# A change to a kernel

A Trainium2 kernel in raw Bass. Each change is traced through the code before it is run; then its result is given, and at the end why.

## The inputs

From the reference program:

~~~python
D_MODEL = 1024
BATCH = 1
SEQ = 256
DEPTH = 2
DEC_BATCH = 8
DEC_SEQ = 1
PAST_LEN = 2048
PAGE_SIZE = 128
F32 = jnp.float32
EPS = 1e-6
CHUNK = 128
N_EVEN = (DEPTH + 1) // 2
N_ODD = DEPTH // 2
D_FF = 2816
SSD_D_INNER = 2 * D_MODEL
SSD_HEAD_DIM = 64
SSD_HEADS = SSD_D_INNER // SSD_HEAD_DIM
SSD_GROUPS = 4
SSD_D_STATE = 128
SSD_CONV = 4
SSD_CONV_CH = SSD_D_INNER + 2 * SSD_GROUPS * SSD_D_STATE
RET_HEADS = 4
RET_QK = D_MODEL
RET_V = 2 * D_MODEL
RET_DK = RET_QK // RET_HEADS
RET_DV = RET_V // RET_HEADS
ROPE_BASE = 10000.0
AB_SIZES = (SSD_D_INNER, SSD_CONV_CH, SSD_HEADS, RET_QK, RET_QK, RET_V, RET_V)
IN_AB = sum(AB_SIZES)
M_HEADS = 4
M_QK = D_MODEL // 2
M_V = D_MODEL
M_DK = M_QK // M_HEADS
M_DV = M_V // M_HEADS
C_SIZES = (M_QK, M_QK, M_V, M_HEADS, M_HEADS, M_V)
IN_C = sum(C_SIZES)
MEM_LEN = 256
X_HEADS = 4
X_HEAD_DIM = D_MODEL // X_HEADS
kernel_name = 'hybrid_ssd_retention_mlstm_macaron_step'
~~~

The reference program's inputs, by name, type and shape:

~~~text
x_prompt: float32 [1, 256, 1024]
x_sample: float32 [8, 1, 1024]
cache_mem_k: float32 [2, 8, 256, 4, 256]
cache_mem_v: float32 [2, 8, 256, 4, 256]
state_conv: float32 [1, 8, 3, 3072]
state_ssm: float32 [1, 8, 32, 64, 128]
state_ret: float32 [1, 8, 4, 256, 512]
state_mlstm_c: float32 [1, 8, 4, 128, 256]
state_mlstm_n: float32 [1, 8, 4, 128]
state_mlstm_m: float32 [1, 8, 4]
mem_prompt: float32 [1, 256, 1024]
norm_ffn1: float32 [2, 1024]
w_ffn1_in: float32 [2, 1024, 5632]
w_ffn1_out: float32 [2, 2816, 1024]
norm_mix: float32 [2, 1024]
w_in_ab: float32 [1, 1024, 11296]
ssd_conv_w: float32 [1, 4, 3072]
ssd_conv_b: float32 [1, 3072]
ssd_dt_bias: float32 [1, 32]
ssd_a_log: float32 [1, 32]
ssd_d: float32 [1, 32]
ssd_norm: float32 [1, 2048]
w_out_ab: float32 [1, 4096, 1024]
w_in_c: float32 [1, 1024, 3080]
mlstm_i_bias: float32 [1, 4]
mlstm_f_bias: float32 [1, 4]
mlstm_norm: float32 [1, 1024]
w_out_c: float32 [1, 1024, 1024]
norm_xattn: float32 [2, 1024]
norm_mem: float32 [2, 1024]
w_xq: float32 [2, 1024, 1024]
w_xkv: float32 [2, 1024, 2048]
w_xo: float32 [2, 1024, 1024]
norm_ffn2: float32 [2, 1024]
w_ffn2_in: float32 [2, 1024, 5632]
w_ffn2_out: float32 [2, 2816, 1024]
norm_final: float32 [1024]
~~~

## The kernel

This version passes the check below. Parts that the changes do not touch are left out, as marked.

~~~python
from contextlib import ExitStack
import numpy as np
import concourse.bass as bass
from concourse import mybir
F32 = mybir.dt.float32
F32R = mybir.dt.float32r
ALU = mybir.AluOpType
ACT = mybir.ActivationFunctionType
AX = mybir.AxisListType.X
P = 128
D = 1024
KD = D // P
NP = 256
NS = 8
T = NP + NS
FF = 2816
KF = FF // P
EPS = 1e-6
# ... lines 19 to 22 left out
RH, RDK, RDV = 4, 256, 512
# ... lines 24 to 28 left out
def build(nc, A, O):
    with ExitStack() as ctx:
# ... lines 31 to 33 left out
        def place(name, shape, dt=F32, at=None):
            n = int(np.prod(shape[1:])) * 4
            if at is None:
                at = top[0]
                top[0] += (n + 31) // 32 * 32
            return nc.alloc_sbuf_tensor_at(name, shape, dt, offset=at)
# ... lines 40 to 47 left out
        ones = place("ones", [P, P])
# ... lines 49 to 66 left out
        xt = place("xt", [P, 3, T])
# ... lines 68 to 70 left out
        acc = place("acc", [P, 2, T], at=gate_at)
        rstd1 = place("rstd1", [P, 1, T])
        REG = top[0]
        psum = ctx.enter_context(nc.psum_tensor("psum", [P, 8, 512], F32))
# ... lines 75 to 93 left out
        acc_done = sem_of("acc_done")
        xss_done = sem_of("xss_done")
# ... lines 96 to 98 left out
        tpa = sem_of("tpa")
# ... lines 100 to 102 left out
        stored = {"sp": sem_of("stored_sp"), "pool": sem_of("stored_pool")}
# ... lines 104 to 106 left out
        stores = {"sp": 0, "pool": 0}
        tot = dict(nx=0, xq=0, xacc=0, chunk=0, use=0, ffn=0, gate=0, stores=0, sq=0, grp=0, app=0, xt=0, tp=0)
        def link(eng, which, ins):
            count[which] += 1
            ins.then_inc(order[which], 1)
            eng.wait_ge(order[which], count[which])
        def store(eng, which, out, src):
            stores[which] += 16
            eng.dma_start(out, src).then_inc(stored[which], 16)
        stages = []
        class Stage:
            def sp(S, e): pass
            def pe(S, e): pass
            def act(S, e): pass
            def dve(S, e): pass
            def pool(S, e): pass
        def walk(eng, n, fn, last=0, first=0):
# ... lines 124 to 142 left out
        class Linear(Stage):
            def __init__(S, W, n, kt, tiles, parts, rhs, ready=None, act=None, dve=None, cpu=1, cols=T, turned=False, per=0, kwise=None, pool=None, hooks=None, early=False, ahead=None, straight=False, mid=None, kready=None, late=False):
# ... lines 145 to 163 left out
            def sp(S, e):
# ... lines 165 to 181 left out
            def pe(S, e):
                if S.ready:
                    S.ready(e)
                def mul(i, r):
                    c, half, par = S.c0 + r, r % S.cpu, (S.use0 + r // S.cpu) % 2
                    in_halves = isinstance(i, int) and c == 0
                    e.wait_ge(*((first_half, 2) if in_halves else (lo_done, i * 4 + (c + 1))))
                    if half == 0:
                        e.wait_ge(bank_free, i * (4 // S.cpu) + (S.use0 + r // S.cpu + 1))
# ... lines 191 to 210 left out
                    for t in range(S.tiles):
                        out = psum[:, 2 * par + t, 0:S.cols]
                        for k in range(S.kt):
                            kk = k if isinstance(S.rhs, list) else half * S.kt + k
                            first, final = half == 0 and k == 0, half == S.cpu - 1 and k == S.kt - 1
                            if S.turned:
# ... lines 217 to 219 left out
                                m = e.matmul(out, al, wh[:, k, :], start=False, stop=final)
                            else:
# ... lines 222 to 224 left out
                                m = e.matmul(out, b, hi[:, kk, 0:S.cols], start=False, stop=final)
# ... lines 226 to 230 left out
                walk(e, S.n, mul, first=max([0 if S.kwise is None else 1] + [l + 1 for l in (*S.hooks, *S.ahead, *S.mid)]))
            def evict(S, e, fn, which, i, r):
                if fn is None or r % S.cpu != S.cpu - 1:
                    return
                e.wait_ge(chunk_done, i * 4 + (S.c0 + r + SLOTS + 1))
                u = r // S.cpu
                fn(e, i * (4 // S.cpu) + u, (S.use0 + u) % 2, i * (4 // S.cpu) + (S.use0 + u))
            def both(S, e, split, fn, which):
# ... lines 239 to 250 left out
                walk(e, S.n, step, last=min(S.n, LEAD), first=S.n - min(S.n, LEAD) if S.straight else min(S.n - min(S.n, LEAD), max([0] + [l + 1 for l in (*S.hooks, *S.ahead, *S.mid)])))
# ... lines 252 to 271 left out
            def dve(S, e):
                S.base = count["lin"]
                S.both(e, Linear.split_lo, S.edve, "dve")
                count["lin"] = S.base + S.per * (S.n // S.cpu)
# ... lines 276 to 307 left out
        def residual(W, n, kt, tiles, parts, rhs, scale, gcol, ready=None, cpu=1, hooks=None, by_token=False, kwise=None, final=None, kready=None):
# ... lines 309 to 321 left out
            def act(e, l, par, use):
                if final:
                    e.wait_ge(bank_free, use + 3)
                    final(l)
# ... lines 326 to 330 left out
            def dve(e, l, par, use):
                ps = psum[:, 2 * par:2 * par + tiles, 0:T]
                xs = x[:, l * tiles:(l + 1) * tiles, :]
                if by_token:
                    part = ht[:, par:par + 1, :]
                    link(e, "dve", e.scalar_tensor_tensor(out=part, in0=ps, scalar=scale, in1=rstd1[:, :, :], op0=ALU.mult, op1=ALU.mult))
                    e.tensor_tensor(xs, xs, part, ALU.add).then_inc(bank_free, 1)
                else:
                    e.scalar_tensor_tensor(out=xs, in0=ps, scalar=scale, in1=xs, op0=ALU.mult, op1=ALU.add).then_inc(bank_free, 1)
# ... lines 340 to 344 left out
            def pool(S, e):
                e.wait_ge(bank_free, u0 + 2)
                e.memset(acc[:, :, :], 0.0).then_inc(acc_done, 1)
                def add(i, r):
                    if r % cpu != cpu - 1:
                        return
                    u = r // cpu
                    l = i * (4 // cpu) + u
                    par = (S.use0 + u) % 2
                    at = slice(0, 2) if tiles == 2 else slice(par, par + 1)
                    e.wait_ge(bank_free, i * (4 // cpu) + (S.use0 + u + 3))
                    e.wait_ge(acc_done, l + (a0 + 1))
                    xs = x[:, bass.ds(l * tiles, tiles), :]
# ... lines 358 to 364 stand in the diff
                e.tensor_scalar(dst[:, bass.ds(l * 2, 2), :], psum[:, 2 * par:2 * par + 2, 0:n], scale, None,
                                ALU.mult).then_inc(bank_free, 1)
            return dve
        rstd_two = rstd1[:, :, :].to_broadcast([P, 2, T])
        def scaled_out(dst, scale=1.0):
            def dve(e, l, par, use):
                e.scalar_tensor_tensor(out=dst[:, bass.ds(l * 2, 2), :], in0=psum[:, 2 * par:2 * par + 2, 0:T], scalar=scale, in1=rstd_two,
                                       op0=ALU.mult, op1=ALU.mult).then_inc(bank_free, 1)
            return dve
        class Stat(Stage):
            def __init__(S, src, groups, g, out, wait=None, n=T):
                S.src, S.groups, S.g, S.out, S.wait, S.n = src, groups, g, out, wait, n
                S.q0, S.g0 = tot["sq"], tot["grp"]
                tot["sq"] += groups * g
                tot["grp"] += groups
                stages.append(S)
            def act(S, e):
                for t in range(S.groups * S.g):
# ... lines 383 to 386 left out
                    nc.scalar.activation(sq[:, t % 2, 0:S.n], S.src[:, t, 0:S.n], ACT.Square).then_inc(sq_ready, 1)
# ... lines 388 to 391 left out
            def pe(S, e):
                for t in range(S.groups * S.g):
# ... lines 394 to 399 left out
                    e.matmul(psum[:, SSB, 0:S.n], ones[:, :], sq[:, t % 2, 0:S.n], start=t % S.g == 0,
                             stop=t % S.g == S.g - 1).then_inc(ss_done, 1)
            def dve(S, e):
                for G in range(S.groups):
                    e.wait_ge(sd_done, S.g0 + G + 1)
                    e.reciprocal(S.out[:, G, 0:S.n], S.out[:, G, 0:S.n]).then_inc(rstd_done, 1)
        class Apply(Stage):
            def __init__(S, src, groups, g, rs, gcol, hi, lo, n=T, wait=None, out=None, groups_done=None):
                S.src, S.g, S.rs, S.gcol, S.hi, S.lo, S.n, S.tiles = src, g, rs, gcol, hi, lo, n, groups * g
                S.a0, S.x0, S.rgrp, S.wait, S.out = tot["app"], tot["xt"], tot["grp"] if groups_done is None else groups_done, wait, out
                if out is None:
                    tot["app"] += S.tiles
                    tot["xt"] += S.tiles
                stages.append(S)
            def scale(S, e, t):
# ... lines 415 to 417 left out
                else:
                    if S.a0 + t >= 3:
                        e.wait_ge(xn_ready, S.a0 + t - 2)
                    dst = xt[:, (S.x0 + t) % 3, 0:S.n]
# ... lines 422 to 425 left out
            def sub(S, e, t):
                e.wait_ge(xh_done, S.a0 + t + 1)
                e.tensor_tensor(S.lo[:, t, 0:S.n], xt[:, (S.x0 + t) % 3, 0:S.n], S.hi[:, t, 0:S.n].bitcast(F32),
                                ALU.subtract).then_inc(xn_ready, 1)
            def dve(S, e):
# ... lines 431 to 433 left out
                for t in range(S.tiles):
                    ins = S.scale(e, t)
                    if S.out is not None:
                        link(e, "dve", ins)
# ... lines 438 to 443 left out
            def act(S, e):
                if S.out is not None:
                    return
                for t in range(S.tiles):
                    e.wait_ge(xt_done, S.x0 + t + 1)
                    nc.scalar.activation(S.hi[:, t, 0:S.n], xt[:, (S.x0 + t) % 3, 0:S.n], ACT.Copy).then_inc(xh_done, 1)
# ... lines 450 to 452 left out
        class XStat(Stage):
            def __init__(S):
                S.n, S.acc = tot["nx"], tot["xacc"]
                stages.append(S)
            def pe(S, e):
                e.wait_ge(acc_done, S.acc)
                e.matmul(psum[:, 5, 0:T], ones[:, :], acc[:, 0, :], start=True, stop=False)
                e.matmul(psum[:, 5, 0:T], ones[:, :], acc[:, 1, :], start=False, stop=True).then_inc(xss_done, 1)
            def dve(S, e):
                e.wait_ge(xsd_done, S.n)
                e.reciprocal(rstd1[:, 0, :], rstd1[:, 0, :]).then_inc(xrs_done, 1)
                e.wait_ge(xrs_done, S.n)
            def act(S, e):
                e.wait_ge(xss_done, S.n)
                nc.scalar.activation(rstd1[:, 0, :], psum[:, 5, 0:T], ACT.Sqrt, scale=1.0 / D, bias=eps).then_inc(xsd_done, 1)
# ... lines 468 to 472 left out
        class Turn(Stage):
            def __init__(S, items, ready=None, act_ready=None, dve_ready=None):
                S.items, S.ready, S.ar, S.dr = items, ready, act_ready, dve_ready
                S.n0 = tot["tp"]
                tot["tp"] += len(items)
                stages.append(S)
            def pe(S, e):
                if S.ready:
                    S.ready(e)
                for j, (pieces, _) in enumerate(S.items):
                    n = S.n0 + j
                    if n >= 2:
                        e.wait_ge(tpd if n % 2 else tpa, n // 2)
# ... lines 486 to 488 left out
            def run(S, e, par):
                if (S.ar, S.dr)[par]:
                    (S.ar, S.dr)[par](e)
                for j, (_, evict) in enumerate(S.items):
                    n = S.n0 + j
                    if n % 2 == par:
                        e.wait_ge(tp_done, n + 1)
                        evict(e, psum[:, 6 + par, :], par).then_inc(tpd if par else tpa, 1)
            def act(S, e): S.run(e, 0)
            def dve(S, e): S.run(e, 1)
# ... lines 499 to 504 left out
        def turned():
            n = tot["tp"]
            def w(e):
                e.wait_ge(tpa, (n + 1) // 2)
# ... lines 509 to 524 left out
        class Head(Stage):
            n0, a0 = tot["tp"], tot["app"]
            def sp(S, e):
                src = A["x_prompt"].rearrange("o (b p) d -> p (o b) d", p=P)
                for half in range(2):
                    c = slice(half * 512, (half + 1) * 512)
                    e.dma_start(xtok[:, :, c], src[:, :, c]).then_inc(x_in[half], 16)
            def pool(S, e):
# ... lines 533 to 536 left out
                e.memset(ones[:, :], 1.0).then_inc(ones_set, 1)
# ... lines 538 to 546 left out
            def pe(S, e):
# ... lines 548 to 553 left out
                for k0 in range(0, KD, 2):
                    n = 2 + k0 // 2
                    e.wait_ge(x_in[k0 // 4], 16)
                    e.wait_ge(tpd if n % 2 else tpa, n // 2)
# ... lines 558 to 570 left out
            def act(S, e):
# ... lines 572 to 576 left out
                half = KD * P
                e.wait_ge(tp_done, 1)
                nc.scalar.activation(g1[:, 0:16], psum[:, 6, 0:16], ACT.Copy).then_inc(tpa, 1)
                e.wait_ge(tp_done, 3)
                nc.scalar.activation(x[:, 0:2, 0:NP], psum[:, 6, :].rearrange("p (k n) -> p k n", k=2), ACT.Copy).then_inc(tpa, 1)
                e.wait_ge(tpa, 2)
# ... lines 583 to 587 left out
                nc.scalar.activation(x[:, 4:6, 0:NP], psum[:, 6, :].rearrange("p (k n) -> p k n", k=2), ACT.Copy).then_inc(tpa, 1)
                e.wait_ge(landed[0], 32)
                nc.scalar.activation(whi[:, 0, 0:half], raw[:, 0, 0:half], ACT.Copy).then_inc(first_half, 1)
                e.wait_ge(tpa, 3)
                S.high(e, 4)
                nc.scalar.activation(whi[:, 0, half:2 * half], raw[:, 0, half:2 * half], ACT.Copy).then_inc(hi_done, 1)
# ... lines 594 to 596 left out
                for b in range(2):
                    nc.scalar.activation(xsq[:, :], xtok[:, b, :], ACT.Square, accum_out=rtok[:, b:b + 1]).then_inc(tok, 1)
                    e.wait_ge(tok, b + 1)
                nc.scalar.activation(xsq[0:NS, :], xstok[:, :], ACT.Square, accum_out=rtok[0:NS, 2:3]).then_inc(tok, 1)
# ... lines 601 to 603 left out
                nc.scalar.activation(rtok[0:NS, 2:3], rtok[0:NS, 2:3], ACT.Sqrt, scale=1.0 / D, bias=cols[0:NS, 61:62]).then_inc(tok, 1)
            def dve(S, e):
                half = KD * P
# ... lines 607 to 616 left out
                e.tensor_tensor(wlo[:, 0, 0:half], raw[:, 0, 0:half], whi[:, 0, 0:half].bitcast(F32), ALU.subtract).then_inc(first_half, 1)
# ... lines 618 to 631 left out
            def pe(S, e):
                e.wait_ge(tok, 5)
                for b in range(2):
                    e.matmul(psum[:, SSB, b * P:(b + 1) * P], rtok[:, b:b + 1].to_broadcast([P, P]), ident[:, :], start=True, stop=True)
                e.matmul(psum[:, SSB, NP:T], rtok[0:NS, 2:3].to_broadcast([NS, P]), ident[0:NS, 0:NS], start=True, stop=True).then_inc(tok, 1)
        class HeadRstd(Stage):
            def dve(S, e):
                e.wait_ge(tok, 6)
                link(e, "dve", e.tensor_copy(rstd1[:, 0, :], psum[:, SSB, 0:T]))
        class Gains(Stage):
            def __init__(S):
                S.t = turned()
                stages.append(S)
            def act(S, e):
                S.t(e)
            def dve(S, e):
                S.t(e)
# ... lines 649 to 655 left out
        class Rows40(Stage):
            def __init__(S, src, dst, tiles, bank0, ready):
                S.src, S.dst, S.n, S.bank0, S.ready = src, dst, tiles // 4, bank0, ready
                S.r0 = tot["rows"]
                tot["rows"] += S.n
# ... lines 661 to 674 left out
            def dve(S, e):
                for j in range(S.n):
                    e.wait_ge(rows_hi, S.r0 + j + 1)
                    d = S.dst[32:40, j * 512:(j + 1) * 512]
                    e.tensor_tensor(d, psum[32:40, S.bank0 + j % 2, :], d.bitcast(F32), ALU.subtract).then_inc(rows_lo, 1)
# ... lines 680 to 705 left out
                def dve(S, e):
                    for q, n in kept:
                        e.wait_ge(q, n)
# ... lines 709 to 712 left out
                def pe(S, e):
                    e.wait_ge(h_ready, f0 + KF + 2)
# ... lines 715 to 748 left out
        def mixer_ab():
            W = A["w_in_ab"][0]
# ... lines 751 to 787 left out
            hist_turn = behind(lambda: Turn([([(crow[:, t * P:(t + 1) * P], 24, P, (t - t0) * 24) for t in range(t0, t0 + 12)],
                   lambda e, bank, par, t0=t0: mv(e, par, hist[:, t0:t0 + 12, :], bank[:, 0:288].rearrange("p (t q) -> p t q", t=12)))
# ... lines 790 to 803 left out
            def conv_taps(e, l, par):
                e.wait_ge(conv_own, l + 1)
                n = 0
                for j in (2, 1, 0):
                    for q in range(2):
# ... lines 809 to 813 left out
                        e.scalar_tensor_tensor(out=a, in0=(sg, ht)[par][:, q, 0:NP - d], scalar=w_conv(j, l, q),
                                               in1=a, op0=ALU.mult, op1=ALU.add).then_inc(conv_seq, 1)
# ... lines 816 to 828 left out
            class ConvSilu(Stage):
                def __init__(S, l):
                    S.l = l
# ... lines 832 to 835 left out
            class TurnX(Stage):
                def __init__(S, l):
                    S.l = l
# ... lines 839 to 851 left out
            ut_turn = [behind(lambda: Turn([([(utail[:, t, :], P, 11, (t - t0) * P) for t in range(t0, t0 + 4)],
                       lambda e, bank, par, t0=t0: mv(e, par, ctok[:, t0 * P:(t0 + 4) * P], bank[0:11, :]))], ready=at_least(conv_own, t0 // 2 + 2)))
# ... lines 854 to 865 left out
                def dve(S, e):
                    e.wait_ge(d_in, 1)
                    e.tensor_copy(cols[0:32, 40:44:2], psum[0:32, 5, 0:2])
                    e.tensor_copy(cols[:, 0:16], psum[:, 5, 2:18]).then_inc(d_in, 1)
                    e.wait_ge(d_in, 2)
            class Select(Stage):
                def dve(S, e):
                    e.tensor_tensor(sel[:, :], ident[0:40, 0:NS], ident[0:40, 32:40], ALU.add).then_inc(sel_done, 1)
                    e.tensor_tensor(sum2, ident[0:16, 0:8], ident[0:16, 8:16], ALU.add)
                    link(e, "dve", e.tensor_tensor(ones3[:, :], ident[0:96, 0:32], ident[0:96, 32:64], ALU.add))
                    e.tensor_tensor(pick[:, :], ones3[:, :], ident[0:96, 64:96], ALU.add).then_inc(sel_done, 1)
            class RotScale(Stage):
                def dve(S, e):
                    e.wait_ge(consts, CONSTS)
                    link(e, "dve", e.tensor_tensor(rot[:, :, :], rot[:, :, :], rstd1[:, :, :].to_broadcast([P, 4, T]), ALU.mult))
# ... lines 881 to 884 left out
            def dt_dve(e, l, par, use):
                link(e, "dve", e.tensor_tensor(rw[:, 1, :], psum[0:32, 2 * par, 0:T], rstd1[0:32, 0, :], ALU.mult))
                e.tensor_scalar(rw[:, 0, :], rw[:, 1, :], cols[0:32, 40:41], None, ALU.add).then_inc(bank_free, 1)
# ... lines 888 to 895 left out
            class ConvEnd(Stage):
                def dve(S, e):
# ... lines 898 to 900 left out
                    for j in range(3):
                        w = g2[:, j * CT:(j + 1) * CT].unsqueeze(2).to_broadcast([P, CT, NS])
                        link(e, "dve", e.tensor_tensor(jh[:, :, :], hist[:, :, j:24:3], w, ALU.mult))
                        e.tensor_tensor(v, v, jh[:, :, :], ALU.add).then_inc(conv_seq, 1)
# ... lines 905 to 998 left out
            class SSDStart(Stage):
                def pe(S, e):
                    tm_ready(e)
                    e.wait_ge(xbc_ready, 13)
                    for g in range(4):
                        if g == 3:
                            e.wait_ge(dte_ready, 1)
                        B, C = xbc[:, 16 + g, :], xbc[:, 20 + g, :]
                        e.matmul(psum[:, 4 + g, 0:NP], B[:, 0:P], C[:, 0:NP], start=True, stop=True)
                        e.matmul(psum[:, 4 + g, NP:NP + P], B[:, P:NP], C[:, P:NP], start=True, stop=True).then_inc(cb_done, 1)
                def dve(S, e):
                    e.wait_ge(stored["pool"], 48)
                    e.wait_ge(consts, CONSTS + 16)
                    for g in range(4):
                        e.wait_ge(cb_done, g + 1)
                        e.tensor_tensor(CBm[:, g, :], psum[:, 4 + g, 0:384], mask[:, :], ALU.mult).then_inc(cb_ready, 1)
            class SSDState(Stage):
                def __init__(S, j4):
                    S.j4 = j4
# ... lines 1018 to 1036 left out
                def pool(S, e):
                    if S.j4 == 0:
                        tm_ready(e)
                        e.wait_ge(stored["pool"], 48)
# ... lines 1041 to 1050 left out
            class RowsThree(Stage):
                def __init__(S, rest):
                    S.rest = rest
# ... lines 1054 to 1081 left out
                def pe(S, e):
                    ssd_sums(e, 0)
            TURNS = (0, 2, 1, 3)
            class SSDHeads(Stage):
                def __init__(S, s):
                    S.s = s
# ... lines 1088 to 1147 left out
            def ssd_out_pair(e, j):
# ... lines 1149 to 1152 left out
                e.scalar_tensor_tensor(out=v, in0=v, scalar=dcol[:, j:j + 1], in1=psum[:, 6 + j % 2, 0:NP], op0=ALU.mult,
                                       op1=ALU.add).then_inc(y_out_, 1)
# ... lines 1155 to 1162 left out
                def dve(S, e):
                    for j in (14, 15):
                        ssd_out_pair(e, j)
# ... lines 1166 to 1184 left out
            for t in range(0, 16, 2):
                items.append(([(vf[:, t + q // 2, (q % 2) * P:(q % 2 + 1) * P], P, P, (q % 2) * 256 + (q // 2) * P) for q in range(4)],
                              lambda e, bank, par, t=t: mv(e, par, v_tm[:, :, t * P:(t + 2) * P], bank.rearrange("p (b n) -> p b n", b=2))))
# ... lines 1188 to 1215 left out
            class SSDSample(Stage):
                def __init__(S, u):
                    S.u = u
# ... lines 1219 to 1242 left out
                def keep(S, e, u):
                    e.wait_ge(h_new, u + 1)
                    e.dma_start(st_view(O[7], u), hb[:, u % 4, :, :]).then_inc(hb_out[u % 4], 16)
# ... lines 1246 to 1253 left out
                def dve(S, e):
                    if S.u >= 1:
                        S.update(e, S.u - 1)
                def update(S, e, u):
# ... lines 1258 to 1260 left out
                    for j in range(8):
                        v, n = hb[:, u % 4, j, :], (j // 4) * P
                        ins = e.scalar_tensor_tensor(out=v, in0=psum[:, 5 - u % 2, n:n + P], scalar=xdt[:, 8 * (u % 2) + j, b:b + 1],
# ... lines 1264 to 1266 left out
                    for j in range(8):
# ... lines 1268 to 1270 left out
                        e.tensor_tensor_reduce(jk[:, j % 4, :], hb[:, u % 4, j, :], psum[:, 5 - u % 2, c:c + P],
                                               1.0, 0.0, ALU.mult, ALU.add, ysm[:, 8 * (u % 2) + j, b:b + 1]).then_inc(hy_done, 1)
            class SSDEnd(SSDSample):
                def pool(S, e): pass
                def pe(S, e): pass
# ... lines 1276 to 1278 left out
                def dve(S, e):
                    S.update(e, 2 * NS - 1)
# ... lines 1281 to 1287 left out
            class RetScores(Stage):
                def __init__(S, h, before):
                    S.h, S.before = h, before
# ... lines 1291 to 1305 left out
            class RetValues(Stage):
                def __init__(S, n):
                    S.n = n
# ... lines 1309 to 1323 left out
            class RetState(Stage):
                def __init__(S, i, before):
                    S.i, S.before = i, before
# ... lines 1327 to 1333 left out
                def act(S, e):
# ... lines 1335 to 1340 left out
                    e.dma_start(O[8][0, 0, i // 2, (i % 2) * P:(i % 2 + 1) * P, :], rst[:, i % 2, :]).then_inc(rS_stored[i % 2], 16)
# ... lines 1342 to 1396 left out
            class RetItem(Stage):
                def __init__(S, i):
                    S.i = i
# ... lines 1400 to 1419 left out
                def keep(S, e, i):
                    e.wait_ge(s_new, i + 1)
                    e.dma_start(sv(O[9], i), sb[:, buf(i), :, :]).then_inc(s_out[buf(i)], 16)
# ... lines 1423 to 1429 left out
                def update(S, e, i):
# ... lines 1431 to 1433 left out
                    for d in range(2):
                        v = sb[:, buf(i), d, :]
                        ins = e.scalar_tensor_tensor(out=v, in0=psum[:, 6 + i % 2, :], scalar=ks[:, 2 * h + d, b:b + 1], in1=v,
                                                     op0=ALU.mult, op1=ALU.add)
                    ins.then_inc(s_new, 1)
                def dve(S, e):
                    if S.i >= 1:
                        S.update(e, S.i - 1)
            class RetLast(Stage):
                def dve(S, e):
                    RetItem(N_RET - 1).update(e, N_RET - 1)
# ... lines 1445 to 1447 left out
            def gated_late(dst, stash, q0, final, ready=None):
# ... lines 1449 to 1453 left out
                def mul(e, l, par):
                    e.wait_ge(gate_ready, l + (q0 + 1))
                    d = dst[:, 2 * l:2 * l + 2, 0:NP]
                    ins = e.tensor_tensor(d, d, (sg, ht)[par][:, :, 0:NP], ALU.mult)
# ... lines 1458 to 1468 left out
                    def dve(S, e):
                        mul(e, final - 1, (tot_use0 + final - 1) % 2)
# ... lines 1471 to 1510 left out
            class RetCopy(Stage):
                def __init__(S, h):
                    S.h = h
# ... lines 1514 to 1522 left out
            class RetOut(Stage):
                def __init__(S):
                    S.grp = tot["grp"]
# ... lines 1526 to 1535 left out
                def dve(S, e):
                    e.wait_ge(rr_turned, 1)
                    e.wait_ge(ret_tail, 1)
                    for q in range(2):
                        v = heads(r8)[:, q:RH:2, :, :]
                        ins = e.tensor_tensor(v, v, psum[:, 4 + 2 * q, 0:P].rearrange("p (h t b) -> p h t b", h=RH, b=NS)[:, q:RH:2, :, :], ALU.add)
                    ins.then_inc(ret_tail, 1)
                def act(S, e):
# ... lines 1544 to 1546 left out
                    nc.scalar.activation(sqs, r8, ACT.Square).then_inc(ret_tail, 1)
            class RetSplit(Stage):
                def pe(S, e):
                    e.wait_ge(ret_tail, 3)
                    for t in range(4):
                        m = e.matmul(psum[:, 4, 0:RH * NS], ones[:, :], heads(sqs)[:, :, t, :], start=t == 0, stop=t == 3)
                    m.then_inc(ret_tail, 1)
                def dve(S, e):
                    e.wait_ge(ret_tail, 4)
                    e.tensor_scalar(rss[:, :, :], psum[:, 4, 0:RH * NS].rearrange("p (h b) -> p h b", h=RH), 1.0 / RDV, EPS, ALU.mult, ALU.add).then_inc(ret_tail, 1)
# ... lines 1557 to 1592 left out
                def pe(S, e):
                    e.wait_ge(hy_done, 16 * NS)
# ... lines 1595 to 1625 left out
            def add_y(e, l, par, use):
                xs = x[:, l:l + 1, :]
                e.tensor_tensor(xs, xs, psum[:, 2 * par:2 * par + 1, 0:T], ALU.add).then_inc(bank_free, 1)
# ... lines 1629 to 1637 left out
        X = {n: sem_of("x_" + n) for n in ("mem_in", "score", "nmax", "exp", "prob", "pv", "oh", "ol", "qb", "kused", "smax", "sexp", "sprob",
# ... lines 1639 to 1662 left out
        class EarlyKeys(Stage):
            def __init__(S, layer, free):
                nonlocal xbuf
                if xbuf is None:
                    xbuf = cross_buffers()
                S.layer, S.free = layer, free
                stages.append(S)
# ... lines 1670 to 1673 left out
        def cross(layer):
            B = type("B", (), xbuf)
            lc = layer
            region_free = evicted()
            W = A["w_xkv"][layer]
# ... lines 1679 to 1688 left out
                def dve(S, e):
                    for q, n in kept:
                        e.wait_ge(q, n)
# ... lines 1692 to 1696 left out
            mem_turn = behind(lambda: Turn([([(B.mtok[:, q % 2, (k + q // 2) * P:(k + q // 2 + 1) * P], P, P, q * P) for q in range(4)],
                lambda e, bank, par, k=k: mv(e, par, B.mT[:, k:k + 2, :], bank.rearrange("p (k n) -> p k n", k=2))) for k in range(0, KD, 2)],
# ... lines 1699 to 1714 left out
            class SampleScores(Stage):
                def __init__(S, b):
                    S.b = b
                    S.bank = 4 + 2 * (b % 2)
# ... lines 1719 to 1752 left out
            k_turn = behind(lambda: Turn([([(B.Kf[:, k0 + q, b * P:(b + 1) * P], P, P, q * P) for q in range(4)],
                lambda e, bank, par, b=b, k0=k0: mv(e, par, B.Kt[:, b, k0 * P:(k0 + 4) * P], bank)) for b in range(2) for k0 in (0, 4)], ready=k_out))
# ... lines 1755 to 1787 left out
            class SplitValues(Stage):
                def __init__(S, b):
                    S.b = b
# ... lines 1791 to 1796 left out
                def dve(S, e):
                    b = S.b
                    e.wait_ge(X["qh"], NS * lc + b + 1)
                    e.tensor_tensor(B.vl[b // 2 % 2][:, b % 2, :, :], B.vc[b // 2 % 2][:, b % 2, :, :], B.vh[:, b % 2, :, :].bitcast(F32),
                                    ALU.subtract).then_inc(X["ql"], 1)
            class SampleValues(Stage):
                def __init__(S, b):
                    S.b = b
# ... lines 1805 to 1823 left out
                def dve(S, e):
                    e.wait_ge(X["spv"], NS * (lc + 1))
                    e.tensor_copy(B.ost[:, :, :], psum[0:16, 4:6, :]).then_inc(X["ost"], 1)
            class SampleOut(Stage):
                def pe(S, e):
                    e.wait_ge(X["ost"], lc + 1)
                    for t in range(KD):
                        m = e.matmul(psum[:, 5, t * NS:(t + 1) * NS], B.ost[:, t // 4, (t % 4) * P:(t % 4 + 1) * P], sum2, start=True, stop=True)
                    m.then_inc(X["spo"], 1)
# ... lines 1833 to 1835 left out
                def dve(S, e):
                    e.wait_ge(X["soh"], lc + 1)
                    e.tensor_tensor(B.ol[:, :, NP:T], psum[:, 5, 0:64].rearrange("p (t b) -> p t b", t=KD), B.oh[:, :, NP:T].bitcast(F32),
                                    ALU.subtract).then_inc(X["sol"], 1)
            class Scores(Stage):
                def __init__(S, h):
                    S.h = h
# ... lines 1843 to 1854 left out
                def dve(S, e):
                    for u in (2 * S.h, 2 * S.h + 1):
                        e.wait_ge(X["score"], 8 * lc + u + 1)
                        link(e, "dve", e.tensor_reduce(B.st[:, 0, u:u + 1], psum[:, 4 + u % 2, 0:MEM], AX, ALU.max))
                        e.tensor_scalar(B.st[:, 1, u:u + 1], B.st[:, 0, u:u + 1], -XD ** -0.5, None, ALU.mult).then_inc(X["nmax"], 1)
# ... lines 1860 to 1864 left out
            class Divide(Stage):
                def __init__(S, h0):
                    S.h0 = h0
# ... lines 1868 to 1873 left out
            def p_turn(h0):
                return behind(lambda: Turn([([(B.pp[:, 2 * h + lb, m * P:(m + 1) * P], P, P, m * 256 + lb * P) for m in range(2) for lb in range(2)],
                    lambda e, bank, par, h=h: mv(e, par, B.pT[:, h, :], bank)) for h in (h0, h0 + 1)], ready=at_least(X["prob"], 8 * lc + 2 * h0 + 4)))
            p_turns = [p_turn(0), p_turn(2)]
            pt_ready = turned()
            class Values(Stage):
                def __init__(S, h):
                    S.h = h
# ... lines 1882 to 1898 left out
                def dve(S, e):
                    for i in (2 * S.h, 2 * S.h + 1):
                        e.wait_ge(X["oh"], 8 * lc + i + 1)
                        e.tensor_tensor(B.ol[:, i, 0:NP], psum[:, 6 + i % 2, 0:NP], B.oh[:, i, 0:NP].bitcast(F32), ALU.subtract).then_inc(X["ol"], 1)
# ... lines 1903 to 1922 left out
        def mixer_c():
            W = A["w_in_c"][0]
# ... lines 1925 to 1994 left out
            def gates(e, l, par, use):
# ... lines 1996 to 1999 left out
                e.tensor_scalar(gr[:, 1, :], gr[:, 3, :], cols[0:4, 45:46], None, ALU.add).then_inc(bank_free, 1)
# ... lines 2001 to 2038 left out
                def pe(S, e):
                    need(e, "sexp", 1)
                    for h in range(MH):
                        m = e.matmul(psum[:, 4, h * 24:(h + 1) * 24], ident[0:4, h:h + 1].to_broadcast([4, P]), sm[:, 3:6, :].rearrange("h q b -> h (q b)"), start=True, stop=True)
                    on(m, "fi")
# ... lines 2044 to 2047 left out
                def dve(S, e):
                    need(e, "bgd", 1)
                    need(e, "qm", 1)
                    on(e.tensor_tensor(qm[:, :, 0:64:9], q[:, :, NP:T], fib[:, :, 0:NS], ALU.mult), "qm")
            class Scores(Stage):
                def __init__(S, h):
                    S.h = h
# ... lines 2055 to 2091 left out
            class TurnK(Stage):
                def __init__(S, j):
                    S.j = j
# ... lines 2095 to 2121 left out
                def pe(S, e):
                    need(e, "qn", 1)
                    need(e, "qkm", 4)
                    on(e.matmul(psum[:, 4, 0:64], ones[:, :], qn[:, :, :, :].rearrange("p j b h -> p (j b h)"), start=True, stop=True), "dns")
# ... lines 2126 to 2135 left out
                def pe(S, e):
                    need(e, "rden", 2)
                    on(e.transpose(psum[0:32, 4, 0:P], nT[:, :, :].rearrange("p b h -> p (b h)"), ident[:, :]), "nt")
# ... lines 2139 to 2144 left out
            class TurnV(Stage):
                def __init__(S, h):
                    S.h = h
# ... lines 2148 to 2165 left out
            class RowsV(Stage):
                def __init__(S, h, before):
                    S.h, S.before = h, before
                    S.r0 = tot["rows"]
                    tot["rows"] += 1
# ... lines 2171 to 2181 left out
                def dve(S, e):
                    e.wait_ge(rows_hi, S.r0 + 1)
                    d = vsr[32:40, S.h * 256:(S.h + 1) * 256]
                    e.tensor_tensor(d, psum[32:40, 6, 0:256], d.bitcast(F32), ALU.subtract).then_inc(rows_lo, 1)
            class Values(Stage):
                def __init__(S, h, before):
                    S.h, S.before = h, before
# ... lines 2189 to 2214 left out
            class State(Stage):
                def __init__(S, h, before):
                    S.h, S.before = h, before
# ... lines 2218 to 2238 left out
            class Read(Stage):
                def __init__(S, p):
                    S.p = p
# ... lines 2242 to 2258 left out
            class Update(Stage):
                def __init__(S, p, before=None):
                    S.p, S.before = p, before
# ... lines 2262 to 2272 left out
                def dve(S, e):
# ... lines 2274 to 2276 left out
                    for i in range(2):
                        b = 2 * (p % 4) + i
                        c = cb[:, p % NB, i, :]
                        ins = e.scalar_tensor_tensor(out=c, in0=psum[:, 6, i * 256:(i + 1) * 256], scalar=ki[:, h, b:b + 1], in1=c, op0=ALU.mult, op1=ALU.add)
                    on(ins, "cnew")
                def keep(S, e, p):
                    need(e, "cnew", p + 1)
                    e.dma_start(cview(O[11], p), cb[:, p % NB, :, :]).then_inc(cout[p % NB], 16)
# ... lines 2285 to 2295 left out
            tot["stores"] += 80
            pending.extend([(stored["pool"], tot["stores"])] + [(c, n + m) for c, n, m in zip(cout, base, moved)])
# ... lines 2298 to 2301 left out
            class RowsOut(Stage):
                def dve(S, e):
                    need(e, "cused", PAIRS)
                    for r in (slice(64, 72), slice(96, 104)):
                        ins = e.tensor_copy(rrow[r, :], psum[r, 5, :])
                    on(ins, "tail")
            class ColsOut(Stage):
# ... lines 2309 to 2319 left out
                def dve(S, e):
                    go = lambda ins: link(e, "dve", ins)
                    go(e.tensor_tensor(vs4, vs4, by_hi(qkb[:, :, :]), ALU.mult))
                    need(e, "tail", 3)
                    for j in range(2):
                        o = vs4[:, j:MH:2, :, :]
                        ins = e.tensor_tensor(o, o, psum[:, 4 + 3 * j, 0:64].rearrange("p (h i b) -> p h i b", h=MH, i=2)[:, j:MH:2, :, :], ALU.add)
                    go(ins)
                    on(e.tensor_tensor(vs4, vs4, by_hi(dn[:, :, :]), ALU.mult), "tail")
                def act(S, e):
                    need(e, "tail", 4)
                    on(nc.scalar.activation(sqs, vs, ACT.Square), "tail")
            class ColsNorm(Stage):
                def pe(S, e):
                    need(e, "tail", 5)
                    for i in range(2):
                        m = e.matmul(psum[:, 4, 0:32], ones[:, :], sqs[:, i:8:2, :], start=i == 0, stop=i == 1)
                    on(m, "tail")
                def dve(S, e):
                    go = lambda ins: link(e, "dve", ins)
                    go(e.tensor_tensor(vs, vs, g1[:, G_M:G_M + 8].unsqueeze(2).to_broadcast([P, 8, NS]), ALU.mult))
                    need(e, "tail", 6)
                    on(e.tensor_scalar(rss[:, :, :], psum[:, 4, 0:32].rearrange("p (h b) -> p h b", h=MH), 1.0 / MDV, EPS, ALU.mult, ALU.add), "tail")
# ... lines 2343 to 2345 left out
                def act(S, e):
                    need(e, "tail", 7)
                    on(nc.scalar.activation(rss[:, :, :], rss[:, :, :], ACT.Sqrt), "tail")
                    nc.scalar.activation(cols[:, 58:59], ones[:, 0:1], ACT.Sigmoid)
            class ColsSplit(Stage):
                def __init__(S, last):
                    S.t, S.n, S.gates = (slice(6, 8), 11, 4) if last else (slice(0, 6), 8, 3)
# ... lines 2353 to 2361 left out
            class Hold(Stage):
                def __init__(S, wait):
                    S.wait = wait
                def pe(S, e):
                    S.wait(e)
# ... lines 2367 to 2376 left out
            turns = behind(lambda: Turn([([(nrow[:, :], 32, P, 0)], lambda e, bank, par: mv(e, par, nT[:, :, :], bank[:, 0:32].rearrange("p (b h) -> p b h", b=NS))),
                                         ([(src, 4, P, j * 4) for j, src in enumerate((gr[:, 5, 0:P], gr[:, 5, P:NP], gr[:, 1, 0:P], gr[:, 1, P:NP]))],
                                          lambda e, bank, par: mv(e, par, gcs[:, :, :], bank[:, 0:16].rearrange("p (j h) -> p j h", j=4)))],
# ... lines 2380 to 2390 left out
            for h in range(MH):
                t2 = slice(2 * h, 2 * h + 2)
                stats.append(behind(lambda: Stat(v[:, t2, :], 1, 2, rstd4[:, h:h + 1, :], lambda e, t, h=h: need(e, "hh", h + 1) if t == 0 else None, n=NP)))
            stats_out = at_least(sd_done, g0 + 4)
            for h in range(MH):
                t2 = slice(2 * h, 2 * h + 2)
                norms.append(behind(lambda: Apply(v[:, t2, :], 1, 2, rstd4[:, h:h + 1, :], G_M + 2 * h, None, None, n=NP, out=v[:, t2, :], groups_done=g0 + h + 1)))
            v_split = tot["app"]
            for h in range(MH):
                t2 = slice(2 * h, 2 * h + 2)
                splits.append(behind(lambda: Apply(v[:, t2, :], 2, 1, so[:, t2, :], None, oh[:, t2, :], ol[:, t2, :], n=NP, wait=at_least(gate_ready, q_gate + h + 1),
# ... lines 2402 to 2421 left out
                [hold[3]] + stats[3] + [RD[15], UP[12], RowsOut()],
                norms[3] + [UP[13], ColsOut()] + splits[1],
                [UP[14], ColsNorm()] + splits[2] + [ColsSplit(False)],
                [UP[15]]]
            Linear(W, 4, KD, 2, by_cols(W, 1024), (xnh, xnl), dve=scaled_out(v), mid={c: slots[2 * c] for c in range(4)}, hooks={c: slots[2 * c + 1] for c in range(4)})
            Linear(W, 4, KD, 2, by_cols(W, 2056), (xnh, xnl), act=open_gate, dve=scale_gate, mid={c: slots[8 + 2 * c] for c in range(4)},
                   hooks={c: slots[9 + 2 * c] + (splits[3] + [ColsSplit(True)] if c == 3 else []) for c in range(4)})
            Wo = A["w_out_c"][0]
            EarlyKeys(1, lambda e: [e.wait_ge(c, n + m) for c, n, m in zip(cout, base, moved)] and None)
            residual(Wo, 4, KD, 2, by_cols(Wo, 0), (oh, ol), 1.0, G_X + 8, ready=needs("tail", 11), kwise=v_split, kready={6: needs("tail", 14)})
        y_at = H_at + 2 * KF * T * 4
        yT = place("yT", [P, KD, T], at=y_at)
# ... lines 2434 to 2478 stand in the diff
                stages.append(S)
            def act(S, e):
                e.wait_ge(tp_done, S.t0 + KD)
                e.wait_ge(xrs_done, S.n)
# ... lines 2483 to 2488 stand in the diff
                    e.tensor_scalar(ytok[:, 1, half * 512:(half + 1) * 512], psum[:, y_bank(1, half), :], rstdc[:, 1:2], None, ALU.mult).then_inc(tpd, 1)
                e.tensor_scalar(ystok[:, 512:1024], psum[0:NS, y_bank(2, 1), :], rstdc[0:NS, 2:3], None, ALU.mult).then_inc(tpd, 1)
            def sp(S, e):
# ... lines 2492 to 2499 stand in the diff
                e.wait_ge(tpd, d + 3)
                store(e, "sp", O[1].rearrange("b o d -> (b o) d"), ystok[:, :])
        for layer in range(2):
            last = layer == 1
            ffn(layer, A["w_ffn1_in"][layer], A["w_ffn1_out"][layer], G_MIX + 8 * layer, first=layer == 0)
            (mixer_ab if layer == 0 else mixer_c)()
# ... lines 2506 to 2513 stand in the diff
        def _(pe):
            for s in stages:
                s.pe(pe)
        @block.scalar
        def _(act):
            for s in stages:
                s.act(act)
        @block.vector
        def _(dve):
            for s in stages:
                s.dve(dve)
        @block.gpsimd
        def _(pool):
            for s in stages:
                s.pool(pool)
        @block.sync
        def _(sp):
# ... lines 2531 to 2536 stand in the diff
OUTS = [(1, NP, D), (NS, 1, D), (2, 1, MEM, XH, XD), (2, 1, MEM, XH, XD), (1, 1, 3, CONV_CH), (1, NS, 3, CONV_CH),
        (1, 1, SSD_HEADS, SSD_P, SSD_N), (1, NS, SSD_HEADS, SSD_P, SSD_N), (1, 1, RH, RDK, RDV), (1, NS, RH, RDK, RDV),
        (1, 1, MH, MDK, MDV), (1, NS, MH, MDK, MDV), (1, 1, MH, MDK), (1, NS, MH, MDK), (1, 1, MH), (1, NS, MH)]
PAST_LEN = 2048
def constants():
    s, t = np.arange(P)[:, None], np.arange(P)[None, :]
    upper = (s <= t).astype(np.float32)
    mask = np.concatenate([upper, np.ones((P, P), np.float32), upper], 1)
    half = RDK // 2
    inv = np.exp(np.float32(-np.log(10000.0)) * np.arange(half, dtype=np.float32) / np.float32(half)).astype(np.float32)
    pos = np.concatenate([np.arange(NP), np.full(NS, PAST_LEN)]).astype(np.float32)
    ang = (inv[:, None] * pos[None, :]).astype(np.float64)
# ... lines 2549 to 2555 left out
def kernel(**inputs):
# ... lines 2557 to 2564 left out
    O = [nc.dram_tensor(f"out_{i}", shape, F32, kind="ExternalOutput").ap() for i, shape in enumerate(OUTS)]
    build(nc, A, O)
    r = run_bass_kernel_spmd(nc, [arrays], core_ids=[0])
    return tuple(r.results[0][f"out_{i}"] for i in range(len(OUTS)))
~~~

## The check

Each version is built for the chip and then run in the instruction-level simulator with its race detector on. The run must end, and the outputs must be finite and agree with the reference within bounds. A version can fail by a data race, a semaphore race, a deadlock, NaN or inf, wrong values, a read of memory that it has not written, or a refusal by the build. The simulator fills memory that was never written with NaN and refuses most reads of bytes that still belong to an earlier tile.

## Change 1, to the kernel above

~~~diff
--- before.py
+++ after.py
@@ -358,7 +358,7 @@
                     e.tensor_tensor(sq[:, at, :], xs, xs, ALU.mult).then_inc(xs_ready, 1)
                     e.wait_ge(xs_ready, l + (q0 + 1))
                     e.tensor_tensor(acc[:, at, :], acc[:, at, :], sq[:, at, :], ALU.add).then_inc(acc_done, 1)
-                walk(e, S.n, add)
+                walk(e, S.n, add, last=cpu if final else 0)
             return Linear(W, n, kt, tiles, parts, rhs, ready=ready, act=act, dve=dve, cpu=cpu, pool=pool, hooks=hooks, straight=True, kwise=kwise, kready=kready)
         def copy_out(dst, scale=1.0, n=T):
             def dve(e, l, par, use):
@@ -2434,45 +2434,62 @@
         ytok = place("ytok", [P, 2, D], at=y_at + 8448)
         ystok = place("ystok", [NS, D], at=y_at + 8448 + 8192)
         rstdc = place("rstdc", [P, 4], at=y_at + 8448 + 12288)
+        rstdp = place("rstdp", [P, 4], at=y_at + 8448 + 12320)
         y_scaled = sem_of("y_scaled")
         y_bank = lambda part, half: (4 + half, 6 + half, 1 + 2 * half)[part]
         def scale_y(t):
+            if t == KD - 1:
+                nc.scalar.activation(xt[:, 0, :], x[:, t, :], ACT.Square).then_inc(y_scaled, 1)
             nc.scalar.activation(yT[:, t, :], x[:, t, :], ACT.Copy, scale=g1[:, G_FIN + t:G_FIN + t + 1]).then_inc(y_scaled, 1)
         class TurnY(Stage):
             def __init__(S, t):
                 S.t = t
             def pe(S, e):
                 t, c = S.t, slice(S.t % 4 * P, (S.t % 4 + 1) * P)
-                e.wait_ge(y_scaled, t + 1)
+                e.wait_ge(y_scaled, t + 1 + (t == KD - 1))
                 for b in range(2):
                     e.transpose(psum[:, y_bank(b, t // 4), c], yT[:, t, b * P:(b + 1) * P], ident[:, :])
                 e.transpose(psum[0:NS, y_bank(2, t // 4), c], yT[:, t, NP:T], ident[:, :]).then_inc(tp_done, 1)
         class RootTable(Stage):
             def act(S, e):
                 nc.scalar.activation(cols[:, 58:59], ones[:, 0:1], ACT.Sqrt)
+        LAST = ((0, slice(0, P)), (1, slice(P, NP)), (2, slice(NP, T)))
         class LastNorm(Stage):
             def __init__(S):
                 S.n, S.acc, S.bank = tot["nx"], tot["xacc"], 2 * (tot["use"] % 2)
-                stages.append(S)
-            def pe(S, e):
-                e.wait_ge(acc_done, S.acc)
-                for b, s in ((0, slice(0, P)), (1, slice(P, NP)), (2, slice(NP, T))):
-                    o = psum[0:s.stop - s.start, S.bank, b:b + 1]
-                    e.matmul(o, acc[:, 0, s], ones[:, 0:1], start=True, stop=False)
-                    m = e.matmul(o, acc[:, 1, s], ones[:, 0:1], start=False, stop=True)
-                m.then_inc(xss_done, 1)
             def dve(S, e):
-                e.wait_ge(xss_done, S.n)
-                e.tensor_scalar(rstdc[:, 0:2], psum[:, S.bank, 0:2], 1.0 / D, EPS, ALU.mult, ALU.add)
-                e.tensor_scalar(rstdc[0:NS, 2:3], psum[0:NS, S.bank, 2:3], 1.0 / D, EPS, ALU.mult, ALU.add).then_inc(y_scaled, 1)
+                e.wait_ge(xss_done, S.n + 1)
+                e.scalar_tensor_tensor(out=rstdc[:, 0:2], in0=psum[:, 2 - S.bank, 8:10], scalar=1.0 / D, in1=rstdp[:, 0:2], op0=ALU.mult, op1=ALU.add)
+                e.scalar_tensor_tensor(out=rstdc[0:NS, 2:3], in0=psum[0:NS, 2 - S.bank, 10:11], scalar=1.0 / D, in1=rstdp[0:NS, 2:3], op0=ALU.mult,
+                                       op1=ALU.add).then_inc(xss_done, 1)
                 e.wait_ge(xsd_done, S.n)
                 e.reciprocal(rstdc[:, 0:2], rstdc[:, 0:2])
                 e.reciprocal(rstdc[0:NS, 2:3], rstdc[0:NS, 2:3]).then_inc(xrs_done, 1)
                 e.wait_ge(xrs_done, S.n)
             def act(S, e):
-                e.wait_ge(y_scaled, KD + 1)
+                e.wait_ge(xss_done, S.n + 2)
                 nc.scalar.activation(rstdc[:, 0:2], rstdc[:, 0:2], ACT.Sqrt)
                 nc.scalar.activation(rstdc[0:NS, 2:3], rstdc[0:NS, 2:3], ACT.Sqrt).then_inc(xsd_done, 1)
+        class LastSums(Stage):
+            def __init__(S, norm):
+                S.norm = norm
+            def pe(S, e):
+                S = S.norm
+                e.wait_ge(acc_done, S.acc - 1)
+                for b, s in LAST:
+                    o = psum[0:s.stop - s.start, S.bank, b:b + 1]
+                    e.matmul(o, acc[:, 0, s], ones[:, 0:1], start=True, stop=False)
+                    m = e.matmul(o, acc[:, 1, s], ones[:, 0:1], start=False, stop=True)
+                m.then_inc(xss_done, 1)
+                e.wait_ge(y_scaled, KD)
+                for b, s in LAST:
+                    m = e.matmul(psum[0:s.stop - s.start, 2 - S.bank, 8 + b:9 + b], xt[:, 0, s], ones[:, 0:1], start=True, stop=True)
+                m.then_inc(xss_done, 1)
+            def dve(S, e):
+                S = S.norm
+                e.wait_ge(xss_done, S.n)
+                e.tensor_scalar(rstdp[:, 0:2], psum[:, S.bank, 0:2], 1.0 / D, EPS, ALU.mult, ALU.add)
+                link(e, "dve", e.tensor_scalar(rstdp[0:NS, 2:3], psum[0:NS, S.bank, 2:3], 1.0 / D, EPS, ALU.mult, ALU.add))
         class Final(Stage):
             def __init__(S):
                 S.n, S.t0 = tot["nx"], tot["tp"]
@@ -2483,6 +2500,8 @@
                 for half in range(2):
                     nc.scalar.activation(ytok[:, 0, half * 512:(half + 1) * 512], psum[:, y_bank(0, half), :], ACT.Copy, scale=rstdc[:, 0:1]).then_inc(tpa, 1)
                 nc.scalar.activation(ystok[:, 0:512], psum[0:NS, y_bank(2, 0), :], ACT.Copy, scale=rstdc[0:NS, 2:3]).then_inc(tpa, 1)
+                e.wait_ge(tpa, (S.t0 + 1) // 2 + 2)
+                e.dma_start(O[0][0, 0:P, :], ytok[:, 0, :]).then_inc(stored["sp"], 16)
             def dve(S, e):
                 e.wait_ge(tp_done, S.t0 + KD)
                 for half in range(2):
@@ -2492,8 +2511,6 @@
                 a, d = (S.t0 + 1) // 2, S.t0 // 2
                 for half in range(2):
                     c = slice(half * 512, (half + 1) * 512)
-                    e.wait_ge(tpa, a + half + 1)
-                    store(e, "sp", O[0][0, 0:P, c], ytok[:, 0, c])
                     e.wait_ge(tpd, d + half + 1)
                     store(e, "sp", O[0][0, P:NP, c], ytok[:, 1, c])
                 e.wait_ge(tpa, a + 3)
@@ -2506,8 +2523,10 @@
             cross(layer)
             ffn(layer, A["w_ffn2_in"][layer], A["w_ffn2_out"][layer], None if last else G_FFN1 + 8, final=scale_y if last else None,
                 turns={2 * t + 3: [TurnY(t)] + ([RootTable()] if t == 5 else []) for t in range(KD - 1)} if last else {})
+        last_norm = LastNorm()
+        stages.append(LastSums(last_norm))
         stages.append(TurnY(KD - 1))
-        LastNorm()
+        stages.append(last_norm)
         Final()
         block = ctx.enter_context(nc.Block())
         @block.tensor
@@ -2531,6 +2550,8 @@
             for s in stages:
                 s.sp(sp)
             for q in stored:
+                if q == "sp":
+                    stores[q] += 16
                 if stores[q]:
                     assert q == "sp" or stores[q] == tot["stores"]
                     sp.wait_ge(stored[q], stores[q])
~~~

### Trace

1. Hunks in order.
- Pool walk in `residual`: `last=cpu if final else 0`. Touches `acc`, `sq`, `acc_done`, `xs_ready`.
- New `rstdp` at y_at+8448+12320.
- `scale_y`: for t=7 a Square into `xt[:, 0, :]`, with an extra `y_scaled` increment.
- `TurnY`: the wait becomes 9 for t=7.
- `LastNorm`: loses its PE part and self-append; DVE now combines `rstdp` with bank `2 - S.bank`, columns 8 to 10; ACT waits `xss_done`.
- New `LastSums`: PE and DVE parts on `S.bank`, `2 - S.bank` and `rstdp`.
- `Final`: ACT issues one DMA of `ytok[:, 0, :]` on `stored["sp"]`; SP loses two stores and their `tpa` waits.
- Stage order: LastSums, TurnY(7), LastNorm, Final. The end wait adds 16 for "sp".

2. Pool walk: does `last` skip trailing chunks or merely peel them? The body of `walk` is left out. In `both`, `first` is clamped to `S.n - min(S.n, LEAD)` beside `last=min(S.n, LEAD)`, which fits a walk covering n-last chunks. `turns={2 * t + 3: ...}` implies two chunks per tile, so cpu=2 and n=16. Skipping two chunks drops the add with l=7, since `if r % cpu != cpu - 1: return` acts only on every second chunk. Adds l=0..6 remain: one memset plus seven increments, one short of the planned total. That agrees with `e.wait_ge(acc_done, S.acc - 1)`. If `last` only peeled, tile 7 would be counted twice; the printed lines favour skipping.

3. Does anything still need the missing increments? `xs_ready` and `acc_done` are waited inside `add` at values for l ≤ 6, and this is the last residual. The only later printed wait is the one with minus 1. This closes.

4. `scale_y` at t=7. Is `t` a Python int, so that the comparison works? `residual` passes `straight=True`, which sets `first=S.n - min(S.n, LEAD)`, so the walk is unrolled, and `x[:, t, :]` is plain indexing. Before `final(l)` stands `e.wait_ge(bank_free, use + 3)`, so DVE's write of x tile 7 has completed.

5. Are there live readers of `xt` slot 0? The last Apply into xt fed `cross(1)`'s key and value matmuls: DVE writes, ACT reads for `hi`, and `sub` reads and increments `xn_ready`. The PE needs the normalised operand before its products, and these lead through h, the output product, `chunk_done`, DVE's eviction and `bank_free` to this Square. So the `sub` reads precede it along that chain, though ffn's own ready line is left out. ACT's own reads raise `xh_done`, for which `sub` waits, so they precede it along the same chain. `xt` is placed with no `at`; what else is placed on its bytes is left out.

6. `y_scaled` counts: tiles 0..6 give 1..7, Square gives 8, Copy gives 9, all from ACT. LastSums waits KD=8, met only once Square completes. TurnY(7) waits 7+1+1=9, so yT tile 7 is written. TurnY(6) waits 7. The old DVE increment of `y_scaled` is removed together with its only consumer, the `KD + 1` wait.

7. PSUM banks. Take `tot["use"]` even: the last use has parity 1, bank 2; the use before has bank 0. `S.bank`=0, `2 - S.bank`=2. With it odd, the two swap. First trio of matmuls into bank 0: `acc_done` at S.acc-1 means pool passed the `bank_free` wait for tile 6, whose DVE read of bank 0 was therefore finished. Meanwhile DVE may be reading bank 2 for tile 7: a different bank. Second trio into bank 2: Square followed `bank_free` for the last use, so that read is finished. The y banks are 4,5,6,7,1,3, so neither 0 nor 2. DVE reads bank 0 for `rstdp` after `xss_done` n, while PE writes bank 2. No collision.

8. Can repeated `start=True` in one bank damage a neighbour column? The Trainium skill's PSUM page states that the flag clears written bits over the bank, not data. Each column's group (start, then stop) finishes before the next starts, and the second trio has single-matmul groups. Shapes: lhsT `xt[:, 0, 0:128]` with rhs `ones[:, 0:1]` gives [128,1]; the last gives [8,1] at partitions 0..7. Columns 8, 9 and 10 of rows 0..7 are what DVE reads.

9. `xss_done`: before this it stands at n-1 (`XStat` pairs the n-th). PE raises it to n, then n+1; MATMULs complete in program order by the skill's TensorE page. LastSums.dve waits n; LastNorm.dve waits n+1 and raises to n+2 on its second instruction; ACT waits n+2. DVE's increment follows its own n+1 wait, so no threshold can be met by another's increment.

10. DVE operands. `scalar_tensor_tensor` has one PSUM input and one SBUF input, starting at partition 0, output in SBUF: legal, since only one input is PSUM. `rstdp[:, 0:2]` and `rstdp[0:NS, 2:3]` are written in LastSums.dve and `link` waits on the second before LastNorm.dve reads them. The first write carries no increment; it is earlier in VectorE's strict FIFO queue. Arithmetic: sum7/D + EPS, then plus tile7/D, which equals the former value. Sqrt and reciprocal follow through n+2, `xsd_done` n and `xrs_done` n.

11. Does `rstdp` overlap? `ystok` spans 8192..12288 of that area, `rstdc` takes 16 bytes at 12288, `rstdp` 16 bytes at 12320. Disjoint. What else lies at these bytes is left out; growth is 32 bytes, and the write comes after all yT tiles but the last.

12. Deadlock: PE waits in LastSums on ACT's Square, which needs the last product's `chunk_done`, already issued before on PE. TurnY(6) hangs on hook 15, inside the Linear. ACT reaches LastNorm only after `scale_y(7)`. DVE's waits n and n+1 are both PE's. No cycle.

13. `Final`: `tpa` at a stands before; the two ytok halves give a+1, a+2, then ystok a+3. ACT waits a+2 before its DMA, so both halves have landed; DVE writes only `ytok[:, 1]`. SP still waits `tpd` d+1, d+2, d+3 and `tpa` a+3 before its stores, so the ystok halves are covered. The rows stored are disjoint: 0:128 from ACT, 128:256 from SP.

14. `stored["sp"]` is now raised by two queues. Could a wait be met by a mixture? The printed final wait asks for the sum of all SP stores plus 16, reachable only when every DMA has finished, which is the full count that the skill's DMA page requires. The adjustment runs once, after the SP stages have counted their stores. Any intermediate waits are in left-out lines, at stages before the kernel's end.

15. Weighing: no fault is found in the printed lines. The riskiest access is PE reading `acc` at S.acc-1 while pool might still add; `last=cpu` closes it if `walk` skips, as step 2 infers. Second is the reuse of `xt` slot 0, closed by `bank_free, use + 3`. The forecast is a pass.

Verdict before the run: it passes the check (chance of passing: 83 in 100).

### Result

The version passed the check. It also gave the right result on a Trainium2 chip.

## Why change 1 passed

A near version failed with a data race:

~~~text
PsumBankConflict: PSUM bank conflict (core 0): PE WRITE(psum) and the earlier DVE READ(psum) both use PSUM bank 0, partitions 0-31, and nothing orders them: the earlier instruction is DVE instruction #2252 and engine PE is only synchronized with DVE instructions through #2250.
Prior Instruction I-16518 : DVE TensorScalarPtr out=[dt.float32@rstdp_86_set+2:[[4, 8], [1, 1]]] in=[dt.float32@psum_set+2:[[4096, 8], [1, 1]], 0.0009765625, 0.000001] op0=AluOpType.mult reverse0=False op1=AluOpType.add reverse1=False apply_transpose=False is_tensor_scalar_addr=False is_scalar_tensor_tensor=False is_tensor_tensor_scan=False negate_second_output=False  update:S[dve_order]++1
[cut]
~~~

From that version to this one:

~~~diff
--- before.py
+++ after.py
@@ -2460,7 +2460,7 @@
             def dve(S, e):
                 e.wait_ge(xss_done, S.n + 1)
-                e.scalar_tensor_tensor(out=rstdc[:, 0:2], in0=psum[:, S.bank, 8:10], scalar=1.0 / D, in1=rstdp[:, 0:2], op0=ALU.mult, op1=ALU.add)
-                e.scalar_tensor_tensor(out=rstdc[0:NS, 2:3], in0=psum[0:NS, S.bank, 10:11], scalar=1.0 / D, in1=rstdp[0:NS, 2:3], op0=ALU.mult,
-                                       op1=ALU.add).then_inc(y_scaled, 1)
+                e.scalar_tensor_tensor(out=rstdc[:, 0:2], in0=psum[:, 2 - S.bank, 8:10], scalar=1.0 / D, in1=rstdp[:, 0:2], op0=ALU.mult, op1=ALU.add)
+                e.scalar_tensor_tensor(out=rstdc[0:NS, 2:3], in0=psum[0:NS, 2 - S.bank, 10:11], scalar=1.0 / D, in1=rstdp[0:NS, 2:3], op0=ALU.mult,
+                                       op1=ALU.add).then_inc(xss_done, 1)
                 e.wait_ge(xsd_done, S.n)
                 e.reciprocal(rstdc[:, 0:2], rstdc[:, 0:2])
@@ -2468,5 +2468,5 @@
                 e.wait_ge(xrs_done, S.n)
             def act(S, e):
-                e.wait_ge(y_scaled, KD + 2)
+                e.wait_ge(xss_done, S.n + 2)
                 nc.scalar.activation(rstdc[:, 0:2], rstdc[:, 0:2], ACT.Sqrt)
                 nc.scalar.activation(rstdc[0:NS, 2:3], rstdc[0:NS, 2:3], ACT.Sqrt).then_inc(xsd_done, 1)
@@ -2484,5 +2484,5 @@
                 e.wait_ge(y_scaled, KD)
                 for b, s in LAST:
-                    m = e.matmul(psum[0:s.stop - s.start, S.bank, 8 + b:9 + b], xt[:, 0, s], ones[:, 0:1], start=True, stop=True)
+                    m = e.matmul(psum[0:s.stop - s.start, 2 - S.bank, 8 + b:9 + b], xt[:, 0, s], ones[:, 0:1], start=True, stop=True)
                 m.then_inc(xss_done, 1)
             def dve(S, e):
~~~

The tightest place is PSUM bank choice in the split norm. `LastSums.dve` reads `psum[:, S.bank, 0:2]` and `psum[0:NS, S.bank, 2:3]` after `xss_done` reaches n, while PE, which waits only `y_scaled` KD for its second trio, may already be writing. The line that keeps them apart is `e.matmul(psum[0:s.stop - s.start, 2 - S.bank, 8 + b:9 + b], ...)`: the second trio goes to the other even bank.

That bank is free because `scale_y(7)` runs behind `e.wait_ge(bank_free, use + 3)`, after DVE's eviction of the last use.

The near version wrote the second trio into `S.bank`, columns 8 to 10. Its message names PE WRITE(psum) against DVE's read of `psum_set+2` into `rstdp_86_set+2`, bank 0, partitions 0-31: the second `tensor_scalar` of `LastSums.dve`, carrying `dve_order`. PE was synchronised with DVE only through #2250, and the read is #2252. Different columns did not help; the skill's PSUM page says that a PE write and a VectorE access to one bank and quadrant collide whatever the columns, so the rule has both sources.

The other differing lines make LastNorm's read follow the bank and move its handoff to ACT from `y_scaled` to `xss_done` n+2.

The trace in hindsight. Step 7 decided it: bank 0 for the first trio and bank 2 for the second, with "No collision"; the message's bank 0 confirms the even case for `S.bank`. Step 9's count n, n+1, n+2 recounts correctly.

Steps 7 and 9, which decide the verdict, hold. Step 8's last sentence is inexact: DVE reads columns 8 and 9 on all 128 partitions, and only column 10 on rows 0..7. Step 2 rested on `walk`, which is left out, and inferred that `last=cpu` skips the final tile; the pass supports that, since a second count of tile 7 would change the sums and an unreached S.acc - 1 would hang. Step 5 rested partly on ffn's unprinted ready line, step 11 on unprinted neighbours of `rstdp`, step 14 on unprinted intermediate waits; no fault showed there in the simulator, and the chip's result was right.

To carry over. When a matmul reduction is split so that VectorE reads the first part while TensorE may write the second, check that the two parts use different PSUM banks (or quadrants) or are ordered by a wait; different columns of one bank are not enough.
